# Tensor-engine end of the expert loop: the overflow blocks move out of the loop into an If/Else, and the last down product and closing combines become a shared `ending()`

A Trainium2 kernel in raw Bass, reviewed for correctness before it was run.

## The reference

~~~python
import math
import jax, jax.numpy as jnp
from jax import lax
import numpy as np
D_MODEL = 2048
BATCH = 1
SEQ = 256
DEPTH = 1
DEC_BATCH = 8
DEC_SEQ = 4
PAST_LEN = 1024
PAGE_SIZE = 128
MIX_WIDTH = D_MODEL
A_WIDTH = MIX_WIDTH // 2
A_GROUPS = 8
A_CH = A_WIDTH // A_GROUPS
A_CHUNK = 128
B_WIDTH = MIX_WIDTH - A_WIDTH
B_HEADS = 8
B_HEAD_DIM = B_WIDTH // B_HEADS
B_KV_HEADS = 2
B_GQA = B_HEADS // B_KV_HEADS
IDX_HEADS = 16
IDX_DIM = 64
TOPK_MAX = 256
Q_BLOCK = 128
REL_BUCKETS = 32
REL_MAX_DIST = 128
MEM_LEN = 256
MEM_HEADS = 4
MEM_HEAD_DIM = 128
MEM_WIDTH = MEM_HEADS * MEM_HEAD_DIM
N_GROUPS = 4
EXPERTS_PER_GROUP = 4
N_EXPERTS = N_GROUPS * EXPERTS_PER_GROUP
TOP_K_IN_GROUP = 2
EXPERT_FF = 512
EPS = 1e-6
IN_SIZES = (A_WIDTH, A_WIDTH, B_HEADS * B_HEAD_DIM, B_KV_HEADS * B_HEAD_DIM, B_KV_HEADS * B_HEAD_DIM, IDX_HEADS * IDX_DIM, IDX_DIM, IDX_HEADS)
IN_COLS = 2 * A_WIDTH + B_HEADS * B_HEAD_DIM + 2 * B_KV_HEADS * B_HEAD_DIM + IDX_HEADS * IDX_DIM + IDX_DIM + IDX_HEADS
kernel_name = 'hymba_gmlp_dsa_hmoe_decode_step'
def rms_norm(x, gain):
    xf = x.astype(jnp.float32)
    y = xf * lax.rsqrt(jnp.mean(xf * xf, axis=-1, keepdims=True) + EPS)
    return (y * gain.astype(jnp.float32)).astype(x.dtype)
def t5_bucket(dist):
    max_exact = REL_BUCKETS // 2
    d = jnp.maximum(dist, 0)
    ratio = jnp.log(jnp.maximum(d, 1).astype(jnp.float32) / max_exact) / math.log(REL_MAX_DIST / max_exact)
    large = jnp.minimum(max_exact + (ratio * (REL_BUCKETS - max_exact)).astype(jnp.int32), REL_BUCKETS - 1)
    return jnp.where(d < max_exact, d, large)
def gather_rows(rows, idx):
    return jax.vmap(lambda r, i: r[i])(rows, idx)
def project_mixer(n, w_in, a_vnorm, b_qnorm, b_knorm):
    B, T, _ = n.shape
    p = jnp.einsum('btd,dc->btc', n, w_in)
    offs = [int(o) for o in np.cumsum(IN_SIZES)[:-1]]
    a_u, a_v, b_q, b_k, b_v, i_q, i_k, i_w = jnp.split(p, offs, axis=-1)
    u = jax.nn.gelu(a_u, approximate=False)
    vn = rms_norm(jax.nn.gelu(a_v, approximate=False).reshape(B, T, A_GROUPS, A_CH), a_vnorm)
    q = rms_norm(b_q.reshape(B, T, B_HEADS, B_HEAD_DIM), b_qnorm)
    k = rms_norm(b_k.reshape(B, T, B_KV_HEADS, B_HEAD_DIM), b_knorm)
    v = b_v.reshape(B, T, B_KV_HEADS, B_HEAD_DIM)
    qi = i_q.reshape(B, T, IDX_HEADS, IDX_DIM)
    wi = i_w * (IDX_HEADS ** -0.5)
    return u, vn, q, k, v, qi, wi, i_k
def spatial_mix(vc, a_ws, a_b):
    P = vc.shape[2]
    ws = a_ws[:, :P, :P] * jnp.tril(jnp.ones((P, P), a_ws.dtype))
    return jnp.einsum('gts,bnsgc->bntgc', ws, vc) + a_b[:, :P].T[None, None, :, :, None]
def indexer_scores(qi, wi, ki):
    s = jnp.einsum('bqhd,bld->bqhl', qi, ki).astype(jnp.float32) * (IDX_DIM ** -0.5)
    return jnp.einsum('bqh,bqhl->bql', wi.astype(jnp.float32), jax.nn.relu(s))
def sparse_attend(q, k_sel, v_sel, rel_b, valid):
    B, Q, H, Dh = q.shape
    K = k_sel.shape[2]
    qg = q.reshape(B, Q, B_KV_HEADS, B_GQA, Dh)
    logits = jnp.einsum('bqkgd,bqskd->bqkgs', qg, k_sel).astype(jnp.float32) * (Dh ** -0.5)
    logits = logits + rel_b.astype(jnp.float32).reshape(B, Q, K, B_KV_HEADS, B_GQA).transpose(0, 1, 3, 4, 2)
    logits = jnp.where(valid[:, :, None, None, :], logits, -jnp.inf)
    p = jax.nn.softmax(logits, axis=-1).astype(v_sel.dtype)
    o = jnp.einsum('bqkgs,bqskd->bqkgd', p, v_sel)
    return o.reshape(B, Q, H * Dh)
def dsa_prompt(q, k, v, qi, wi, ki, rel_bias):
    B, T = q.shape[:2]
    topk = min(TOPK_MAX, T // 4)
    key_pos = jnp.arange(T)
    def block(i):
        s = i * Q_BLOCK
        qb = lax.dynamic_slice_in_dim(q, s, Q_BLOCK, axis=1)
        qib = lax.dynamic_slice_in_dim(qi, s, Q_BLOCK, axis=1)
        wib = lax.dynamic_slice_in_dim(wi, s, Q_BLOCK, axis=1)
        qpos = s + jnp.arange(Q_BLOCK)
        sc = indexer_scores(qib, wib, ki)
        sc = jnp.where(key_pos[None, None, :] <= qpos[None, :, None], sc, -jnp.inf)
        _, sel = lax.top_k(sc, topk)
        valid = sel <= qpos[None, :, None]
        rel_b = rel_bias[t5_bucket(qpos[None, :, None] - sel)]
        return sparse_attend(qb, gather_rows(k, sel), gather_rows(v, sel), rel_b, valid)
    out = lax.map(block, jnp.arange(T // Q_BLOCK))
    return out.transpose(1, 0, 2, 3).reshape(B, T, B_WIDTH)
def dsa_sample(q, k_new, v_new, qi, wi, ki_new, cache_k, cache_v, cache_idx_k, page_table, rel_bias):
    Bd, S = q.shape[:2]
    past = page_table.shape[1] * PAGE_SIZE
    n_keys = past + S
    topk = min(TOPK_MAX, n_keys // 4)
    ki_past = cache_idx_k[page_table].reshape(Bd, past, IDX_DIM)
    ki_all = jnp.concatenate([ki_past, ki_new.astype(ki_past.dtype)], axis=1)
    qpos = past + jnp.arange(S)
    sc = indexer_scores(qi, wi, ki_all)
    sc = jnp.where(jnp.arange(n_keys)[None, None, :] <= qpos[None, :, None], sc, -jnp.inf)
    _, sel = lax.top_k(sc, topk)
    valid = sel <= qpos[None, :, None]
    sp = jnp.minimum(sel, past - 1)
    phys = gather_rows(page_table, sp // PAGE_SIZE)
    off = sp % PAGE_SIZE
    sn = jnp.clip(sel - past, 0, S - 1)
    is_past = (sel < past)[..., None, None]
    k_sel = jnp.where(is_past, cache_k[phys, off], gather_rows(k_new, sn).astype(cache_k.dtype))
    v_sel = jnp.where(is_past, cache_v[phys, off], gather_rows(v_new, sn).astype(cache_v.dtype))
    rel_b = rel_bias[t5_bucket(qpos[None, :, None] - sel)]
    return sparse_attend(q, k_sel, v_sel, rel_b, valid)
def memory_kv(mem, mem_wk, mem_wv, mem_knorm):
    B, M, _ = mem.shape
    mk = rms_norm(jnp.einsum('bmd,dc->bmc', mem, mem_wk).reshape(B, M, MEM_HEADS, MEM_HEAD_DIM), mem_knorm)
    mv = jnp.einsum('bmd,dc->bmc', mem, mem_wv).reshape(B, M, MEM_HEADS, MEM_HEAD_DIM)
    return mk, mv
def memory_attend(n, mk, mv, mem_wq, mem_qnorm, mem_wo):
    B, T, _ = n.shape
    q = rms_norm(jnp.einsum('btd,dc->btc', n, mem_wq).reshape(B, T, MEM_HEADS, MEM_HEAD_DIM), mem_qnorm)
    logits = jnp.einsum('bthd,bmhd->bhtm', q, mk.astype(q.dtype)).astype(jnp.float32) * (MEM_HEAD_DIM ** -0.5)
    p = jax.nn.softmax(logits, axis=-1).astype(n.dtype)
    o = jnp.einsum('bhtm,bmhd->bthd', p, mv.astype(n.dtype)).reshape(B, T, MEM_WIDTH)
    return jnp.einsum('btc,cd->btd', o, mem_wo)
def hier_moe(n, w_group, b_group, w_router, b_router, w_gate, w_up, w_down):
    B, T, D = n.shape
    xf = n.reshape(B * T, D)
    g_prob = jax.nn.softmax((xf @ w_group + b_group).astype(jnp.float32), axis=-1)
    g_sel = jnp.argmax(g_prob, axis=-1)
    g_gate = jnp.take_along_axis(g_prob, g_sel[:, None], axis=1)
    e_logits = (xf @ w_router + b_router).astype(jnp.float32).reshape(-1, N_GROUPS, EXPERTS_PER_GROUP)
    e_logits = jnp.take_along_axis(e_logits, g_sel[:, None, None], axis=1)[:, 0]
    top_w, top_i = lax.top_k(jax.nn.softmax(e_logits, axis=-1), TOP_K_IN_GROUP)
    top_w = top_w / jnp.sum(top_w, axis=-1, keepdims=True) * g_gate
    expert_id = g_sel[:, None] * EXPERTS_PER_GROUP + top_i
    combine = jnp.einsum('nk,nke->ne', top_w, jax.nn.one_hot(expert_id, N_EXPERTS, dtype=jnp.float32)).astype(xf.dtype)
    y = jnp.zeros_like(xf)
    for e in range(N_EXPERTS):
        h = jax.nn.silu(xf @ w_gate[e]) * (xf @ w_up[e])
        y = y + combine[:, e:e + 1] * (h @ w_down[e])
    return y.reshape(B, T, D)
def post_mixer(h, mix, mk, mv, w_out, norm_mem, mem_wq, mem_qnorm, mem_wo, norm_ffn,
               w_group, b_group, w_router, b_router, w_gate, w_up, w_down):
    h = h + jnp.einsum('btc,cd->btd', mix, w_out)
    h = h + memory_attend(rms_norm(h, norm_mem), mk, mv, mem_wq, mem_qnorm, mem_wo)
    return h + hier_moe(rms_norm(h, norm_ffn), w_group, b_group, w_router, b_router, w_gate, w_up, w_down)
def setup_inputs(seed: int = 0) -> dict:
    key = jax.random.key(seed)
    ks = jax.random.split(key, 40)
    def nrm(i, shape, scale):
        return jax.random.normal(ks[i], shape, jnp.float32) * scale
    def gain(i, shape):
        return 1.0 + nrm(i, shape, 0.02)
    L = DEPTH
    n_pages = PAST_LEN // PAGE_SIZE
    n_pool = (DEC_BATCH * n_pages * 5 + 3) // 4
    perm = jax.random.permutation(ks[0], n_pool)
    page_table = perm[:DEC_BATCH * n_pages].reshape(DEC_BATCH, n_pages).astype(jnp.int32)
    return {
        'x_prompt': nrm(1, (BATCH, SEQ, D_MODEL), 1.0),
        'x_sample': nrm(2, (DEC_BATCH, DEC_SEQ, D_MODEL), 1.0),
        'cache_k': nrm(3, (L, n_pool, PAGE_SIZE, B_KV_HEADS, B_HEAD_DIM), 1.0),
        'cache_v': nrm(4, (L, n_pool, PAGE_SIZE, B_KV_HEADS, B_HEAD_DIM), 1.0),
        'cache_idx_k': nrm(5, (L, n_pool, PAGE_SIZE, IDX_DIM), 1.0),
        'cache_mem_k': nrm(6, (L, DEC_BATCH, MEM_LEN, MEM_HEADS, MEM_HEAD_DIM), 1.0),
        'cache_mem_v': nrm(7, (L, DEC_BATCH, MEM_LEN, MEM_HEADS, MEM_HEAD_DIM), 1.0),
        'page_table': page_table,
        'mem_prompt': nrm(8, (BATCH, MEM_LEN, D_MODEL), 1.0),
        'norm_mix': gain(9, (L, D_MODEL)),
        'w_in': nrm(10, (L, D_MODEL, IN_COLS), D_MODEL ** -0.5),
        'a_vnorm': gain(11, (L, A_GROUPS, A_CH)),
        'a_ws': nrm(12, (L, A_GROUPS, A_CHUNK, A_CHUNK), A_CHUNK ** -0.5),
        'a_b': gain(13, (L, A_GROUPS, A_CHUNK)),
        'b_qnorm': gain(14, (L, B_HEAD_DIM)),
        'b_knorm': gain(15, (L, B_HEAD_DIM)),
        'rel_bias': nrm(16, (REL_BUCKETS, B_HEADS), 0.5),
        'w_out': nrm(17, (L, MIX_WIDTH, D_MODEL), MIX_WIDTH ** -0.5),
        'norm_mem': gain(18, (L, D_MODEL)),
        'mem_wq': nrm(19, (L, D_MODEL, MEM_WIDTH), D_MODEL ** -0.5),
        'mem_wk': nrm(20, (L, D_MODEL, MEM_WIDTH), D_MODEL ** -0.5),
        'mem_wv': nrm(21, (L, D_MODEL, MEM_WIDTH), D_MODEL ** -0.5),
        'mem_qnorm': gain(22, (L, MEM_HEAD_DIM)),
        'mem_knorm': gain(23, (L, MEM_HEAD_DIM)),
        'mem_wo': nrm(24, (L, MEM_WIDTH, D_MODEL), MEM_WIDTH ** -0.5),
        'norm_ffn': gain(25, (L, D_MODEL)),
        'w_group': nrm(26, (L, D_MODEL, N_GROUPS), D_MODEL ** -0.5),
        'b_group': nrm(27, (L, N_GROUPS), 0.01),
        'w_router': nrm(28, (L, D_MODEL, N_EXPERTS), D_MODEL ** -0.5),
        'b_router': nrm(29, (L, N_EXPERTS), 0.01),
        'w_gate': nrm(30, (L, N_EXPERTS, D_MODEL, EXPERT_FF), D_MODEL ** -0.5),
        'w_up': nrm(31, (L, N_EXPERTS, D_MODEL, EXPERT_FF), D_MODEL ** -0.5),
        'w_down': nrm(32, (L, N_EXPERTS, EXPERT_FF, D_MODEL), EXPERT_FF ** -0.5),
    }
def reference(x_prompt, x_sample, cache_k, cache_v, cache_idx_k, cache_mem_k, cache_mem_v, page_table,
              mem_prompt, norm_mix, w_in, a_vnorm, a_ws, a_b, b_qnorm, b_knorm, rel_bias, w_out,
              norm_mem, mem_wq, mem_wk, mem_wv, mem_qnorm, mem_knorm, mem_wo, norm_ffn,
              w_group, b_group, w_router, b_router, w_gate, w_up, w_down):
    hp, hs = x_prompt, x_sample
    Bp, T, _ = x_prompt.shape
    Bd, S, _ = x_sample.shape
    k_p, v_p, ki_p, mk_p, mv_p, k_s, v_s, ki_s, cv_s = [], [], [], [], [], [], [], [], []
    for l in range(DEPTH):
        ffn_args = (w_out[l], norm_mem[l], mem_wq[l], mem_qnorm[l], mem_wo[l], norm_ffn[l],
                    w_group[l], b_group[l], w_router[l], b_router[l], w_gate[l], w_up[l], w_down[l])
        u, vn, q, k, v, qi, wi, ki = project_mixer(rms_norm(hp, norm_mix[l]), w_in[l], a_vnorm[l], b_qnorm[l], b_knorm[l])
        a_out = u * spatial_mix(vn.reshape(Bp, T // A_CHUNK, A_CHUNK, A_GROUPS, A_CH), a_ws[l], a_b[l]).reshape(Bp, T, A_WIDTH)
        b_out = dsa_prompt(q, k, v, qi, wi, ki, rel_bias)
        mk, mv = memory_kv(mem_prompt, mem_wk[l], mem_wv[l], mem_knorm[l])
        hp = post_mixer(hp, jnp.concatenate([a_out, b_out], axis=-1), mk, mv, *ffn_args)
        k_p.append(k); v_p.append(v); ki_p.append(ki); mk_p.append(mk); mv_p.append(mv)
        u, vn, q, k, v, qi, wi, ki = project_mixer(rms_norm(hs, norm_mix[l]), w_in[l], a_vnorm[l], b_qnorm[l], b_knorm[l])
        a_out = u * spatial_mix(vn[:, None], a_ws[l], a_b[l]).reshape(Bd, S, A_WIDTH)
        b_out = dsa_sample(q, k, v, qi, wi, ki, cache_k[l], cache_v[l], cache_idx_k[l], page_table, rel_bias)
        hs = post_mixer(hs, jnp.concatenate([a_out, b_out], axis=-1), cache_mem_k[l], cache_mem_v[l], *ffn_args)
        k_s.append(k); v_s.append(v); ki_s.append(ki); cv_s.append(vn)
    new_k_prompt = jnp.stack(k_p)
    new_v_prompt = jnp.stack(v_p)
    new_idx_k_prompt = jnp.stack(ki_p)
    new_mem_k_prompt = jnp.stack(mk_p)
    new_mem_v_prompt = jnp.stack(mv_p)
    new_k_sample = jnp.stack(k_s)
    new_v_sample = jnp.stack(v_s)
    new_idx_k_sample = jnp.stack(ki_s)
    new_chunk_v_sample = jnp.stack(cv_s)
    return (hp, hs, new_k_prompt, new_v_prompt, new_idx_k_prompt, new_mem_k_prompt, new_mem_v_prompt,
            new_k_sample, new_v_sample, new_idx_k_sample, new_chunk_v_sample)
_drawn_inputs = setup_inputs
def setup_inputs(seed=0):
    import zlib
    import numpy as np
    out = dict(_drawn_inputs(seed))
    spreads = {}
    factors = {'a_vnorm': 7.997,
     'a_b': 3.635,
     'b_qnorm': 8.0,
     'b_knorm': 2.815,
     'norm_mem': 21.775,
     'mem_qnorm': 22.837,
     'b_group': 25.898,
     'b_router': 32.635,
     'norm_ffn': 2.915}
    for name, (base, spread) in spreads.items():
        noise = np.random.default_rng([zlib.crc32(name.encode()), seed]).standard_normal(out[name].shape)
        drawn = base * np.exp(spread * noise) if base else spread * noise
        out[name] = __import__('jax').numpy.asarray(drawn.astype(out[name].dtype))
    for name, factor in factors.items():
        out[name] = (out[name] * factor).astype(out[name].dtype)
    return out
~~~

## The kernel before

This version passed the check below.

Parts that the change does not touch are left out, as marked.

~~~python
import numpy as np
import concourse.bass as bass
from concourse import mybir
from contextlib import ExitStack
F32 = mybir.dt.float32
I32 = mybir.dt.int32
U32 = mybir.dt.uint32
ALU = mybir.AluOpType
ACT = mybir.ActivationFunctionType
AX = mybir.AxisListType
D = 2048
T = 256
NB, NS = 8, 4
R = NB * NS
NT = T + R
KT = D // 128
EPS = 1e-6
PAST, PAGE = 1024, 128
NPAGE = PAST // PAGE
NKEY = PAST + NS
TOPK_P = 64
TOPK_S = 256
NEXP, FF = 16, 512
CAP = 64
NOVF = 8
STRIP = 32
NLIGHT = 5
NEARLY = 2
NFULL = NEXP - NLIGHT
PSTAR = NFULL - 1 + NEARLY
NBK = NFULL + (NLIGHT + 1) // 2
BSTAR = PSTAR - NEARLY // 2
NBLK = NBK + NOVF
EMPTY = 512
BIG = 1.0e30
TAKEN = -3.0e38
SCALE = 128.0 ** -0.5
ROWS = (128, 128, R)
CHUNKS = (9, 7, 8, 6, 4, 5, 2, 3, 0, 1)
TOPK_STEP = 9
# ... lines 41 to 46 left out
NCONST = _at
CONST_COLS["iota_t"] = (NCONST, NT)
BUCKET_COLS = NKEY + 384
# ... lines 50 to 54 left out
def shape_constants():
# ... lines 56 to 68 left out
    put("pick", np.concatenate([np.tile(np.eye(32, dtype=np.float32), (1, 8)), pick]))
# ... lines 70 to 93 left out
def decode_step(nc, consts, buckets, x_prompt, x_sample, cache_k, cache_v, cache_idx_k, cache_mem_k,
# ... lines 95 to 99 left out
    with ctx:
        def sb(name, w, dt=F32):
            return ctx.enter_context(nc.sbuf_tensor(name, [128, w], dt))
        def sem(name):
            return ctx.enter_context(nc.semaphore(name))
        def dram(name, shape, dt=F32):
            return nc.dram_tensor(name, shape, dt, kind="Internal").ap()
        SLOT = 2048
        NSLOT = 4
        MSLOT = 4096
# ... lines 110 to 133 left out
        X = sb("X", 6144)
# ... lines 135 to 139 left out
        NC = sb("NC", 2 * KT * NT)
# ... lines 141 to 144 left out
        C_ = NC[:, KT * NT:2 * KT * NT]
        mixT = C_[:, :].rearrange("p (k t) -> p k t", k=KT)
        memT = C_[:, 0:4096].rearrange("p (k t) -> p k t", k=KT)
        XNN = sb("XNN", 4400 + 2048)
        XN = XNN[:, 0:4400]
# ... lines 150 to 155 left out
        PB = XN[:, 0:2 * NKEY].rearrange("p (b k) -> p b k", b=2)
        PTs = XN[:, 2 * NKEY:2 * NKEY + 2304].rearrange("p (b k) -> p b k", b=2)
        bkt = XN[:, 0:BUCKET_COLS]
        NAT = XNN[:, 4400:6448]
        nat = NAT[:, :].rearrange("p (s t c) -> p s t c", s=2, t=2)
        natS = sb("natS", 256)
        SQ = sb("SQ", 1024)
# ... lines 163 to 186 left out
        PS = ctx.enter_context(nc.psum_tensor("PS", [128, 8, 512], F32))
# ... lines 188 to 191 left out
        def S(name):
            if name not in sems:
                sems[name] = ctx.enter_context(nc.semaphore(name))
# ... lines 195 to 198 left out
        ITEMS = [("in", c, win_v[:, :, c * 512:min(c * 512 + 512, w_in.shape[2])]) for c in CHUNKS[:6]]
# ... lines 200 to 203 left out
        ITEM_OF = {(k, c): n for n, (k, c, _) in enumerate(ITEMS)}
        NITEM = len(ITEMS)
        N_OUT, N_MQ = ITEM_OF["out", 0], ITEM_OF["mq", 0]
        GROUPS = {("in", 7): 3, ("in", 8): 3, ("in", 6): 2, ("in", 4): 3, ("in", 5): 3,
                  ("in", 0): 3, ("in", 1): 3, ("mk", 0): 2}
        AFTER = {n: ([("item", n - 1)] if ITEMS[n - 1][:2] in GROUPS else []) for n in range(1, N_OUT)}
# ... lines 210 to 215 left out
        INSIDE = {(4, 4 + u): [("pair", u)] for u in range(8)}
# ... lines 217 to 230 left out
        FOLDED = [n for n in range(NITEM) if ITEMS[n][0] == "in"]
        READERS = {("in", 9): 2, ("in", 6): 5, ("mk", 0): 1}
        RAW_ITEMS = (("in", 9), ("in", 7), ("in", 8))
        STEP_GROUPS = dict(index_weights=1, spatial_weights=3, spatial=5, memory_rows=8, bias_tables=3,
# ... lines 235 to 252 left out
        UNITS = [(t, h, 128 * (t + 1)) for t in range(2) for h in range(8)]
        W80 = XN[:, 0:80 * KT].rearrange("p (k n) -> p k n", k=KT)
        RELU = XN[:, 0:1024].rearrange("p (b k) -> p b k", b=2)
        RELS = XN[0:64, 2048:2048 + 2 * PAST].rearrange("p (b k) -> p b k", b=2)
        RELN = small[0:64, 320:352]
# ... lines 258 to 267 left out
        PN = sb("PN", 64)
# ... lines 269 to 287 left out
        PSF = PS[:, :, :].rearrange("p b n -> p (b n)")
# ... lines 289 to 292 left out
        UB = XN[:, 0:1024].rearrange("p (u k) -> p u k", u=4)
        PTU = XN[:, 3584:4096].rearrange("p (u c k) -> p u c k", u=2, c=2)
# ... lines 295 to 306 left out
        KEYCUT = ((0, 512), (512, 1024), (1024, NKEY))
        AXX = AX.X
        WHERE = (3, 4, 5, 2, 0, 1)
        ring_at = [ring[:, MSLOT * i:MSLOT * (i + 1)] for i in WHERE] + [XNN[:, 2352:2352 + MSLOT], NC[:, D:D + MSLOT]]
        ring_at.insert(4, nine[:, :])
        NRING = len(ring_at)
        gate_v, up_v = (w[0].rearrange("e (h p k) n -> e p h (k n)", h=2, p=128) for w in (w_gate, w_up))
        down_v = w_down[0].rearrange("e (p k) n -> e p (k n)", p=128)
        LOTS = [(w, h) for h in range(2) for w in (gate_v, up_v)] + [(down_v, q) for q in range(2)]
        NL = len(LOTS)
# ... lines 317 to 319 left out
        XT = C_[:, 1536:2560].rearrange("p (i h r) -> p i h r", i=8, h=2)
# ... lines 321 to 334 left out
        NCOMB, NCOMB_OV = 5, 6
        KEYS_WITH_Q = 9
        TOKENS = (0, 128, NT - 128)
        ROW0 = NBK * CAP
        LAST = [(t, x) for t in range(3) for x in range(2)]
        def sub_of(p):
            return p % 2
        def block_of(p):
            return p if p < NFULL - 1 else NFULL - 1 + (p - NFULL + 1) // 2 if p < PSTAR else BSTAR + (p - PSTAR) // 2 + (p > PSTAR)
        def hidden_of(p):
            return p + 1 + (p > PSTAR)
        def strips_before(p):
# ... lines 347 to 349 left out
        COMBINED_IN = {p: p - 1 for p in range(1, NFULL)}
# ... lines 351 to 358 left out
        MU = len(UNITS)
        UNITS_M = [(t, h, 256) for t in range(2) for h in range(4)]
        NLOT = NEXP * NL
        HELD = [(NLOT - 2 + i) % NRING for i in range(2)]
        SPARE = [i for i in range(NRING) if i not in HELD][:NL]
        FREED = NLOT + NRING - 2
        NCOMB_IN = NCOMB * (NBK - 1)
# ... lines 366 to 406 left out
        def _(sp):
# ... lines 408 to 436 left out
            for e in range(NEXP):
# ... lines 438 to 442 left out
                for i, (wv, part) in enumerate(LOTS):
# ... lines 444 to 447 left out
                    if lot == 7:
                        sp.wait_ge(S("xg_in0"), 16)
                    sp.dma_start(ring_at[lot % NRING], lot_of(wv, expert, part)).then_inc(S(f"moe_in{lot % NRING}"), 16)
            sp.wait_ge(S("route_ready"), 1)
            nov = sp.value_load(ids_nov, min_val=0, max_val=NOVF)
            sp.wait_ge(S("moe_free"), FREED)
            with sp.Fori(0, NOVF) as b:
                with sp.If(b < nov):
                    e = sp.value_load(ids[0:1, bass.ds(b + 91, 1)], min_val=0, max_val=NEXP - 1)
                    for i, (wv, part) in enumerate(LOTS):
                        sp.wait_ge(S("moe_free"), b * NL + (FREED - NL + i + 1))
                        sp.dma_start(ring_at[SPARE[i]], lot_of(wv, e, part)).then_inc(S(f"moe_in{SPARE[i]}"), 16)
            for n, (t, x) in enumerate(LAST):
                sp.wait_ge(S("y_ready"), n + 1)
                y, row = (y_prompt, t * 128) if t < 2 else (y_sample, 0)
                sp.dma_start(bass.AP(y.tensor, row * D + 512 * x, [[D, ROWS[t]], [1024, 2], [1, 512]]),
                             hx[0:ROWS[t], t, :].rearrange("p (h x c) -> p h x c", h=2, x=2)[:, :, x, :])\
                    .then_inc(S("y_stored"), 16)
            sp.wait_ge(S("y_stored"), 16 * len(LAST))
        @block.gpsimd
        def _(pool):
# ... lines 469 to 518 left out
            for b in range(NBK):
                if b == 1:
                    pool.wait_ge(S("xg_in0"), 16)
                if b >= 2:
                    pool.wait_ge(S("xt_ready"), b - 1)
                block_rows(b, b % 2, f"xg_in{b % 2}")
            pool.wait_ge(S("route_ready"), 1)
            nov = pool.value_load(ids_nov, min_val=0, max_val=NOVF)
            for b in range(NOVF):
                with pool.If(nov > b):
                    pool.wait_ge(S("xt_ready"), NBK + b)
                    block_rows(NBK + b, 1, "ov_x")
        @block.tensor
        def _(pe):
# ... lines 533 to 693 left out
            def own_score(u):
# ... lines 695 to 699 left out
                mm(PS[:, 5, 256 * (u % 2):256 * (u % 2) + nk], qT[:, h, t * 128:t * 128 + 128], kT[:, h // 4, 0:nk],
                   start=True, stop=True).then_inc(S("unit_s"), 1)
            def own_probs(u):
                nk = UNITS[u][2]
# ... lines 704 to 894 left out
            for q in range(4):
                next_slot()
                pe.wait_ge(S("h_laid"), 4 * q + 4)
                for h in range(4):
# ... lines 899 to 906 left out
                    if (q, h) == (1, 2):
# ... lines 908 to 912 left out
                        mm(PS[:, 5, 2:2 + R], cc("ones"), sq_sum[:, T:NT], start=True, stop=False)
                        mm(PS[:, 5, 2:2 + R], cc("ones"), sq_tmp[:, T:NT], start=False, stop=True).then_inc(S("h_sums"), 1)
                    if q == 3 and 0 < h < 3:
                        query_sums(h - 1)
# ... lines 917 to 988 left out
            pe.nop().then_inc(S("moe_free"), 2)
            pe.wait_ge(S("unit_o_free"), len(UNITS_M))
            pe.nop().then_inc(S("moe_free"), 1)
            pe.wait_ge(S("m_laid"), 2)
# ... lines 993 to 1056 left out
            slot_table(4, NBLK, 3 * NBLK).then_inc(S("tab_sum"), 1)
            def rows_t(k):
                for i in range(8):
                    put = tr if i else mm
# ... lines 1061 to 1074 left out
            def combine_step(k, s):
                if s == 0:
# ... lines 1077 to 1080 left out
                    else:
                        pe.wait_ge(S("y_strips"), 4 * (k - NFULL + 2 - (k > BSTAR)))
                if NCOMB * k + s:
                    pe.wait_ge(S("comb_free"), NCOMB * k + s)
                combine(k % 2, s, 6).then_inc(S("comb"), 1)
            def combine_over(b, s):
                if s == 0:
                    pe.wait_ge(S("y_out_psum"), b + (NFULL + 1))
                pe.wait_ge(S("comb_free"), b * NCOMB_OV + (NCOMB_IN + s))
                for half in range(2):
                    rows = slice(64 * half, 64 * half + 64)
                    last = mm(PS[:, 6 + half, :], slot_w[rows, 0, TOKENS[s // 2]:TOKENS[s // 2] + 128],
                              ysb[rows, 0, 512 * (s % 2):512 * (s % 2) + 512], start=True, stop=True)
                last.then_inc(S("comb"), 1)
            def lots_of(landed, g):
                return [landed(2 * g + half).rearrange("p (k n) -> p k n", k=8) for half in range(2)]
            def full_products(x, weights, kt):
                for half in range(2):
                    last = mm(PS[64 * half:64 * half + 64, 2, :], x[:, kt % 8, kt // 8, :], weights[half][:, kt % 8, :],
                              start=kt == 0, stop=kt == KT - 1)
                    yield last
            def strip_products(x, sub, bank, weights, kt):
                for c in range(4):
                    last = mm(PS[32 * c:32 * c + 32, bank, 0:256], x[:, kt % 8, kt // 8, STRIP * sub:STRIP * sub + STRIP],
                              weights[c // 2][:, kt % 8, 256 * (c % 2):256 * (c % 2) + 256], start=kt == 0, stop=kt == KT - 1)
                    yield last
            def gate_up(landed, between):
                for kt in range(KT):
                    if kt % 3 == 2:
# ... lines 1110 to 1112 left out
                    for last in full_products(XT, weights, kt):
                        if kt % 8 == 7:
                            last.then_inc(S("moe_free"), 1)
            def star_gate_up(landed, between):
                for g in range(2):
                    weights = lots_of(landed, g)
# ... lines 1119 to 1123 left out
                    for kt in range(8 * g, 8 * g + 8):
                        for c, last in enumerate(strip_products(XT2, 0, 3, weights, kt)):
                            if kt % 8 == 7 and c % 2:
                                last.then_inc(S("moe_free"), 1)
            def light_gate_up(x, sub, landed, between):
                for kt in range(KT):
                    if kt % 3 == 2:
# ... lines 1131 to 1143 left out
            def strip_down(bank, w, f):
# ... lines 1145 to 1147 left out
                return last
            def last_combine(t, x, banks):
                for half in range(2):
                    rows = slice(64 * half, 64 * half + 64)
                    last = mm(PS[0:ROWS[t], banks + half, :], slot_w[rows, (NBK - 1) % 2, t * 128:t * 128 + ROWS[t]],
                              ysb[rows, (NBK - 1) % 2, 512 * x:512 * x + 512], start=True, stop=True)
                last.then_inc(S("last_comb"), 1)
            def hidden_t(bank=3):
                for f in range(4):
                    put = tr if f else mm
                    last = put(PS[:, bank, 64 * f:64 * f + 64], hid[64:128, f:FF:4], cst[64:128, 64:128])
                return last
            def down_products(bank, w, f):
# ... lines 1161 to 1164 left out
                return last
            def down(landed, bank=4):
                for q in range(2):
                    w = landed(4 + q).rearrange("p (f n) -> p f n", f=2)
                    for f in range(2 * q, 2 * q + 2):
                        last = down_products(bank, w, f)
                    last.then_inc(S("moe_free"), 1)
            def star_down(landed):
                for q in range(2):
                    w = landed(4 + q).rearrange("p (f n) -> p f n", f=2)
                    for f in range(2 * q, 2 * q + 2):
                        down_products(4, w, f)
                    for f in range(2 * q, 2 * q + 2):
                        last = strip_down(1, w, f)
                    last.then_inc(S("moe_free"), 1)
            def light_down(bank, landed, done):
                for q in range(2):
                    w = landed(4 + q).rearrange("p (f n) -> p f n", f=2)
                    for f in range(2 * q, 2 * q + 2):
                        last = strip_down(bank, w, f)
                    done(last, q)
            def lots_at(p):
                def landed(i):
                    lot = NL * p + i
                    pe.wait_ge(S(f"moe_in{lot % NRING}"), 16 * (lot // NRING + 1))
                    return ring_at[lot % NRING]
                return landed
            def block_rows_t(b):
                pe.wait_ge(S(f"xg_in{b % 2}"), 16 * (b // 2 + 1))
                if b:
                    pe.wait_ge(S("xt_laid"), b)
                rows_t(b % 2).then_inc(S("xt_ready"), 1)
            keep_clock(5)
            block_rows_t(0)
            def gap(p):
                return lambda s: combine_step(COMBINED_IN[p], s) if p in COMBINED_IN and s < 4 else None
            for p in range(NEXP):
                b, sub = block_of(p), sub_of(p)
                if p == PSTAR:
                    pe.wait_ge(S("xt_laid"), BSTAR + 2)
                    star_gate_up(lots_at(p), gap(p))
                    pe.wait_ge(S("hidden"), PSTAR + 1)
                    hidden_t(2).then_inc(S("ht_ready"), 1)
                    combine_step(COMBINED_IN[p], 4)
                    pe.wait_ge(S("hidden"), PSTAR + 2)
                    strip_hidden_t(hid_star).then_inc(S("ht_ready"), 1)
                    pe.wait_ge(S("ht_laid"), PSTAR + 2)
                    star_down(lots_at(p))
                    continue
                pe.wait_ge(S("xt_laid"), b + 1)
                if p < NFULL - 1:
                    gate_up(lots_at(p), gap(p))
                    block_rows_t(p + 1)
                    pe.wait_ge(S("hidden"), p + 1)
                    hidden_t().then_inc(S("ht_ready"), 1)
                    if p:
                        combine_step(p - 1, 4)
                    pe.wait_ge(S("ht_laid"), p + 1)
                    if p:
                        pe.wait_ge(S("y_out_psum"), p)
                    down(lots_at(p))
                    continue
                light_gate_up(rows_of(b), sub, lots_at(p), gap(p))
                if sub and b + 1 < NBK:
                    pe.wait_ge(S("y_strips"), strips_before(p))
                    block_rows_t(b + 1)
                pe.wait_ge(S("hidden"), hidden_of(p))
                strip_hidden_t(hid).then_inc(S("ht_ready"), 1)
                if b + 1 == BSTAR and sub:
                    block_rows_t(BSTAR + 1)
                if p in COMBINED_IN:
                    combine_step(COMBINED_IN[p], 4)
                if p == NEXP - 1:
                    pe.wait_ge(S("route_ready"), 1)
                    pe.wait_ge(S("comb_free"), NCOMB_IN)
                    nov = pe.value_load(ids_nov, min_val=0, max_val=NOVF)
                    with pe.If(nov > 0):
                        with pe.Fori(0, NOVF) as o:
                            with pe.If(o < nov):
                                def landed(i):
                                    lots = len(range(SPARE[i], NLOT, NRING))
                                    pe.wait_ge(S(f"moe_in{SPARE[i]}"), o * 16 + 16 * (lots + 1))
                                    return ring_at[SPARE[i]]
                                pe.wait_ge(S("ov_x"), o * 16 + 16)
                                rows_t(1).then_inc(S("xt_ready"), 1)
                                pe.wait_ge(S("xt_laid"), o + (NBK + 1))
                                gate_up(landed, lambda s: None)
                                pe.wait_ge(S("hidden"), o + (NEXP + 2))
                                hidden_t(2).then_inc(S("ht_ready"), 1)
                                pe.wait_ge(S("ht_laid"), o + (NEXP + 2))
                                down(landed, 0)
                                for s in range(NCOMB_OV):
                                    combine_over(o, s)
                                pe.wait_ge(S("comb_free"), o * NCOMB_OV + (NCOMB_IN + NCOMB_OV))
                pe.wait_ge(S("ht_laid"), hidden_of(p))
                if p < NEXP - 1:
                    light_down(4 + sub, lots_at(p), lambda last, q: last.then_inc(S("moe_free"), 1))
                else:
                    light_down(4 + sub, lots_at(p), lambda last, q: last.then_inc(S("y_last"), 1))
            pe.wait_ge(S("y_strips"), 2 * (NLIGHT + 1))
            for n, (t, x) in enumerate(LAST[:4]):
                last_combine(t, x, 2 * n)
            pe.wait_ge(S("y_ready"), 1)
            for half in range(2):
                rows = slice(64 * half, 64 * half + 64)
                for x in range(2):
                    last = mm(PS[32 * x:32 * x + 32, half, :], slot_w[rows, (NBK - 1) % 2, T:NT],
                              ysb[rows, (NBK - 1) % 2, 512 * x:512 * x + 512], start=True, stop=True)
            last.then_inc(S("last_comb"), 1)
        @block.scalar
        def _(act):
            A = nc.scalar.activation
            own = Chain(act, "act_step")
            misc = [0]
            act.dma_start(ident, consts[:, 0:128]).then_inc(S("ident_in"), 16)
            for i, g in enumerate((norm_mix, norm_mem, norm_ffn, norm_mix)):
                act.dma_start(gain_rows[16 * i:16 * i + 16, :], g[0].rearrange("(k p) -> k p", p=128)).then_inc(S("gain_in"), 16)
            act.dma_start(gcol[:, 48:64].rearrange("p (h k) -> p h k", h=2),
                          norm_ffn[0].rearrange("(h p k) -> p h k", h=2, p=128)).then_inc(S("gcol_in"), 16)
            def row_squares():
                for t in range(2):
                    act.wait_ge(S(f"x_in{t}"), 16)
                    if t:
                        act.wait_ge(S("rowsq"), t)
                    A(nT_[:, 0:D], hx[:, t, :], ACT.Square, accum_out=xss[:, t:t + 1]).then_inc(S("rowsq"), 1)
                for t in range(1, 3):
                    for q in range(4):
                        act.wait_ge(S("xr_ready"), 4 * t + q + 1)
                        rows = PS[:, (4 * t + q) % 8, :].rearrange("p (k t) -> p k t", k=4)[:, :, 0:ROWS[t]]
                        A(xT[:, 4 * q:4 * q + 4, t * 128:t * 128 + ROWS[t]], rows, ACT.Copy).then_inc(S("x_laid_a"), 1)
            def take():
                n = misc[0]
                misc[0] += 1
                act.wait_ge(S("misc_ready"), n + 1)
                return PS[:, 6 + n % 2, :]
            def gave(last):
                last.then_inc(S("misc_free"), 1)
            def evacuate(n):
                kind, c, _ = ITEMS[n]
                b, ps = n % 2, 3 * (n % 2)
                act.wait_ge(S("ring_free"), 4 * (n + 1))
                if n >= 2:
                    before = ITEMS[n - 2][:2]
                    if before in READERS:
                        act.wait_ge(S(f"stored_{before[0]}{before[1]}"), 16 * READERS[before])
                    if before in (("in", 2), ("in", 3)):
                        item_normed(act, n - 2)
                fn = ACT.Gelu if kind == "in" and c < 4 else ACT.Copy
                width = ITEMS[n][2].shape[2]
                if n == 1:
                    act.wait_ge(S("acc_out"), 1)
                if n and n in FOLDED:
                    A(spart, PS[:, strip_bank(n), :], ACT.Copy).then_inc(S("part"), 1)
                if n == 0:
# ... lines 1319 to 1346 left out
            def item_layout(n):
                kind, c, _ = ITEMS[n]
                if (kind, c) == ("in", 6):
                    gave(A(kT.rearrange("p h t -> p (h t)"), take(), ACT.Copy))
                    gave(A(kTs[:, 0:64], take()[:, 0:64], ACT.Copy))
                    return
                rows = {"mk": lambda: mkTv,
                        "in": lambda: (qiT[:, 4 * (c - 7):4 * (c - 7) + 4, :] if c in (7, 8) else
                                       qT[:, 4 * (c - 4):4 * (c - 4) + 4, :] if c in (4, 5) else
# ... lines 1356 to 1479 left out
            for c in range(2):
                for j in range(4):
                    act.dma_start(abS[32 * j:32 * j + 32, c:c + 1],
                                  bass.AP(a_b.tensor, 512 * c + 128 * j, [[0, 8], [1, 4], [1, 1]])).then_inc(S("ws_in"), 16)
                    act.dma_start(wsS[32 * j:32 * j + 32, 4 * c:4 * c + 4],
                                  bass.AP(a_ws.tensor, (4 * c + j) * 128 * 128, [[0, 8], [128, 4], [1, 4]])).then_inc(S("ws_in"), 16)
            act.dma_start(abP[:, 0:8], a_b[0].rearrange("g t -> t g"), allow_slow_non_contiguous=True).then_inc(S("ws_in"), 16)
            steps = dict(index_weights=index_weights, spatial_weights=spatial_weights, memory_rows=memory_rows, bias_tables=bias_tables)
            inside["spatial"] = spatial
# ... lines 1489 to 1618 left out
            def full_silu(p):
                at = 2 * NBLK + block_of(p)
                act.wait_ge(S("moe_free"), NL * p + NRING + 4)
                A(sg[64:128, :], PS[0:64, 2, :], ACT.Silu, scale=tabF[0:64, at:at + 1]).then_inc(S("silu"), 1)
            def full_hidden(p, bank):
                act.wait_ge(S("ht_ready"), p + 1)
                A(hT, PS[:, bank, 0:256].rearrange("p (f r) -> p f r", f=4), ACT.Copy).then_inc(S("ht_laid"), 1)
            def strip_hidden(n):
                act.wait_ge(S("ht_ready"), n)
                A(hTs, PS[:, 3, 0:4 * STRIP].rearrange("p (f r) -> p f r", f=4), ACT.Copy).then_inc(S("ht_laid"), 1)
            def strip_rows(b, sub, bank):
                act.wait_ge(S("comb"), NCOMB * (b - 1))
                for x in range(2):
                    last = A(ysb[64 + STRIP * sub:64 + STRIP * sub + STRIP, b % 2, 512 * x:512 * x + 512],
                             PS[64 + 32 * x:96 + 32 * x, bank, :], ACT.Copy)
                last.then_inc(S("y_strips"), 1)
            for p in range(NEXP):
                b, sub = block_of(p), sub_of(p)
# ... lines 1637 to 1639 left out
                elif p == PSTAR:
# ... lines 1641 to 1644 left out
                    strip_hidden(PSTAR + 2)
                    act.wait_ge(S("moe_free"), NL * p + NRING + NL)
                    strip_rows(BSTAR + 1, 0, 1)
                else:
                    act.wait_ge(S("moe_free"), NL * p + NRING + 4)
                    A(sg[64:128, 0:256], PS[0:64, 2, 0:256], ACT.Silu,
                      scale=strips[0:64, sub, b + 1 - NFULL:b + 2 - NFULL]).then_inc(S("silu"), 1)
                    strip_hidden(hidden_of(p))
                    if p < NEXP - 1:
                        act.wait_ge(S("moe_free"), NL * p + NRING + NL)
                        strip_rows(b, sub, 4 + sub)
            act.wait_ge(S("route_ready"), 1)
            nov = act.value_load(ids_nov, min_val=0, max_val=NOVF)
            with act.Fori(0, NOVF) as b:
                with act.If(b < nov):
                    act.wait_ge(S("moe_free"), b * NL + (FREED + 4))
                    act.wait_ge(S("ov_rs"), b + 1)
                    A(sg[64:128, :], PS[0:64, 2, :], ACT.Silu, scale=over_rs[0:64, :]).then_inc(S("silu"), 1)
                    act.wait_ge(S("ht_ready"), b + (NEXP + 2))
                    A(hT, PS[:, 2, 0:256].rearrange("p (f r) -> p f r", f=4), ACT.Copy).then_inc(S("ht_laid"), 1)
            act.wait_ge(S("y_last"), 2)
            strip_rows(NBK - 1, 1, 5)
            for name, count in stored:
                act.wait_ge(S(name), count)
        @block.vector
        def _(dve):
            V = nc.vector
# ... lines 1672 to 1674 left out
            TT, TS, STT = V.tensor_tensor, V.tensor_scalar, V.scalar_tensor_tensor
# ... lines 1676 to 1683 left out
            def first_rows():
# ... lines 1685 to 1708 left out
                TT(spart[0:80, 0:NT], spart[0:80, 0:NT], PS[0:80, 6, 0:NT], ALU.mult).then_inc(S("part"), 1)
            def group_norm(x, g, count, gain, out=None):
                sq = SQ[:, 0:count * 128].rearrange("p (g d) -> p g d", g=count)
                own(TT(sq, x, x, ALU.mult))
# ... lines 1713 to 1766 left out
            own(V.tensor_reduce(gsum[:, 0:8], pages, AXX, ALU.add))
            TS(gidx, gsum[:, 0:8], 16.0, cc("sub"), ALU.mult, ALU.add).then_inc(S("gidx_ready"), 1)
            dve.wait_ge(S("rel_in"), 16)
            TT(relX.rearrange("p (h q) -> p h q", h=8), bc(relR, 2, [128, 8, 4]),
# ... lines 1771 to 1822 left out
            def own_unit(u):
# ... lines 1824 to 1830 left out
                own(TT(buf, buf, workP[:, t, 0:nk], ALU.add))
                V.tensor_reduce(st_neg[:, u % 4:u % 4 + 1], buf, AXX, ALU.max, negate=True).then_inc(S("unit_max"), 1)
                dve.wait_ge(S("unit_exp"), u + 1)
                own(V.reciprocal(st_inv[:, u % 4:u % 4 + 1], st_sum[:, u % 4:u % 4 + 1]))
                TS(buf, buf, st_inv[:, u % 4:u % 4 + 1], None, ALU.mult).then_inc(S("unit_normed"), 1)
            def first_keys():
                for g in range(8):
# ... lines 1838 to 1863 left out
            def sample_max(x):
                dve.wait_ge(S("s_logits"), x + 1)
                V.tensor_reduce(st_neg[:, x:x + 1], PSF[:, 1536 * x:1536 * x + NKEY], AXX, ALU.max, negate=True).then_inc(S("s_max"), 1)
            def sample_probs(x):
                dve.wait_ge(S("s_exp"), x + 1)
# ... lines 1869 to 1907 left out
            for h in range(4):
                dve.wait_ge(S("q_squared"), h + 1)
                TS(mqTv[:, h, :], PS[:, h, 0:NT], qcol, None, ALU.mult).then_inc(S("q_laid"), 1)
            def by_row(out, x, rs):
                own(TT(out[:, 0:8].rearrange("p (t h) -> p t h", t=2), x[:, 0:8].rearrange("p (t h) -> p t h", t=2),
# ... lines 1913 to 1928 left out
            def mem_sample_max():
                dve.wait_ge(S("m_qk"), 1)
                V.tensor_reduce(rx[:, 0:1], PS[:, 6, 0:256], AXX, ALU.max, negate=True).then_inc(S("m_max"), 1)
            def mem_sample_norm():
                dve.wait_ge(S("m_exp"), 1)
                own(V.reciprocal(rx[:, 2:3], rx[:, 1:2]))
                TS(PBm, PBm, rx[:, 2:3], None, ALU.mult).then_inc(S("m_probs"), 1)
            for u in range(len(UNITS_M) + 1):
                if u < len(UNITS_M):
# ... lines 1938 to 1948 left out
                if v >= 0:
                    at = slice(v % 4, v % 4 + 1)
                    dve.wait_ge(S("unit_exp"), MU + v + 1)
                    own(V.reciprocal(st_inv[:, at], st_sum[:, at]))
                    TS(SQv[:, v % 4, :], SQv[:, v % 4, :], st_inv[:, at], None, ALU.mult).then_inc(S("unit_normed"), 1)
                if u == 3:
                    mem_sample_max()
# ... lines 1956 to 1959 left out
            own(TT(sooner, bc(cc("iota_e")[:, 0:4], 1, [128, 4, 4]), bc(cc("iota_e")[:, 0:4], 2, [128, 4, 4]), ALU.is_lt))
            dve.wait_ge(S("unit_pt"), len(UNITS_M))
            own(TT(lower, bc(cc("iota_e"), 1, [128, 16, 16]), bc(cc("iota_e"), 2, [128, 16, 16]), ALU.is_lt))
            own(TS(caps, cc("iota_e")[:, 0:4], float(CAP), None, ALU.mult))
# ... lines 1964 to 1988 left out
            own(chosen(AS[:, 0:2, :], slice(0, 2), 128, 1.0, ALU.is_le))
            chosen(AS[0:R, 2:3, :], slice(2, 3), R, 1.0, ALU.is_le).then_inc(S("picked"), 1)
            for i in range(2):
                own(chosen(AA3[:, 3 * i:3 * i + 3, :], slice(0, 3), 128, float(i), ALU.is_equal))
# ... lines 1993 to 2070 left out
            def combined(k, steps):
                for s in steps:
                    dve.wait_ge(S("comb"), NCOMB * k + s + 1)
                    add_rows(s).then_inc(S("comb_free"), 1)
            def lay_rows(x=XT):
                return TT(x, PSF[:, 0:1024].rearrange("p (i h r) -> p i h r", i=8, h=2), gain_x, ALU.mult)
            dve.wait_ge(S("gcol_in"), 16)
            dve.wait_ge(S("xt_ready"), 1)
            lay_rows().then_inc(S("xt_laid"), 1)
            own(TT(upto, under, extra, ALU.add))
            own(V.tensor_copy(ids_nov, upto[0:1, 15:16]))
# ... lines 2082 to 2086 left out
            own(V.tensor_reduce(r_own, lo, AXX, ALU.add))
            V.tensor_copy(ids_exp, r_own).then_inc(S("route_ready"), 1)
            for sub in range(2):
                for c in range(4):
# ... lines 2091 to 2095 left out
            def full_hidden(p):
                dve.wait_ge(S("silu"), p + 1)
                at = 2 * NBLK + block_of(p)
                STT(hid[64:128, :], PS[64:128, 2, :], tabF[64:128, at:at + 1], sg[64:128, :],
                    ALU.mult, ALU.mult).then_inc(S("hidden"), 1)
            def full_rows(p):
                dve.wait_ge(S("moe_free"), NL * p + NRING + NL)
                V.tensor_copy(ysb[:, block_of(p) % 2, :], PSF[:, 2048:3072]).then_inc(S("y_out_psum"), 1)
            def strip_rows(b, sub, bank):
                for x in range(2):
                    last = V.tensor_copy(ysb[STRIP * sub:STRIP * sub + STRIP, b % 2, 512 * x:512 * x + 512],
                                         PS[32 * x:32 * x + 32, bank, :])
                last.then_inc(S("y_strips"), 1)
            def next_rows(b, x):
                dve.wait_ge(S("xt_ready"), b + 1)
                lay_rows(x).then_inc(S("xt_laid"), 1)
            for p in range(NEXP):
                b, sub = block_of(p), sub_of(p)
# ... lines 2114 to 2123 left out
                elif p == PSTAR:
                    full_hidden(p)
                    dve.wait_ge(S("silu"), PSTAR + 2)
                    STT(hid_star[64:128, :], PS[64:128, 3, 0:256], strips[64:128, 0, BSTAR + 2 - NFULL:BSTAR + 3 - NFULL],
                        sg_star[64:128, :], ALU.mult, ALU.mult).then_inc(S("hidden"), 1)
                    combined(COMBINED_IN[p], (4,))
                    full_rows(p)
                    strip_rows(BSTAR + 1, 0, 1)
                else:
                    dve.wait_ge(S("silu"), hidden_of(p))
                    STT(hid[64:128, 0:256], PS[64:128, 2, 0:256], strips[64:128, sub, b + 1 - NFULL:b + 2 - NFULL],
                        sg[64:128, 0:256], ALU.mult, ALU.mult).then_inc(S("hidden"), 1)
                    if sub and b + 1 < NBK:
                        next_rows(b + 1, rows_of(b + 1))
# ... lines 2138 to 2141 left out
                    if p < NEXP - 1:
                        dve.wait_ge(S("moe_free"), NL * p + NRING + NL)
                        strip_rows(b, sub, 4 + sub)
            nov = dve.value_load(ids_nov, min_val=0, max_val=NOVF)
            with dve.Fori(0, NOVF) as b:
                with dve.If(b < nov):
                    dve.wait_ge(S("xt_ready"), b + (NBK + 1))
                    lay_rows().then_inc(S("xt_laid"), 1)
                    slot_weights(0, tabF[:, bass.ds(b + NBK, 1)], tabF[:, bass.ds(b + (NBLK + NBK), 1)])
                    TS(over_rs, cc("ones")[:, 0:1], tabF[:, bass.ds(b + (2 * NBLK + NBK), 1)], None, ALU.mult).then_inc(S("ov_rs"), 1)
                    dve.wait_ge(S("silu"), b + (NEXP + 2))
                    STT(hid[64:128, :], PS[64:128, 2, :], over_rs[64:128, :], sg[64:128, :], ALU.mult, ALU.mult)\
                        .then_inc(S("hidden"), 1)
                    dve.wait_ge(S("moe_free"), b * NL + (FREED + NL))
                    V.tensor_copy(ysb[:, 0, :], PSF[:, 0:1024]).then_inc(S("y_out_psum"), 1)
                    for s in range(NCOMB_OV):
                        dve.wait_ge(S("comb"), b * NCOMB_OV + (NCOMB_IN + s + 1))
                        if s < 4:
                            last = add_rows(s)
                        else:
                            out = hx[0:R, 2, :].rearrange("p (h x c) -> p h x c", h=2, x=2)[:, :, s - 4, :]
                            last = TT(out, out, PS[96:128, 6:8, :], ALU.add)
                        last.then_inc(S("comb_free"), 1)
            dve.wait_ge(S("y_last"), 2)
            strip_rows(NBK - 1, 1, 5)
            for n, (t, x) in enumerate(LAST):
                dve.wait_ge(S("last_comb"), min(n, 4) + 1)
                out = hx[0:ROWS[t], t, :].rearrange("p (h x c) -> p h x c", h=2, x=2)[:, :, x, :]
                rows = PS[:, 2 * n:2 * n + 2, :] if t < 2 else PS[32 * x:32 * x + 32, 0:2, :]
                TT(out, out, rows, ALU.add).then_inc(S("y_ready"), 1)
_INS = ['x_prompt', 'x_sample', 'cache_k', 'cache_v', 'cache_idx_k', 'cache_mem_k', 'cache_mem_v', 'page_table',
        'mem_prompt', 'norm_mix', 'w_in', 'a_vnorm', 'a_ws', 'a_b', 'b_qnorm', 'b_knorm', 'rel_bias', 'w_out',
        'norm_mem', 'mem_wq', 'mem_wk', 'mem_wv', 'mem_qnorm', 'mem_knorm', 'mem_wo', 'norm_ffn', 'w_group',
        'b_group', 'w_router', 'b_router', 'w_gate', 'w_up', 'w_down']
_OUTS = [(1, T, D), (NB, NS, D), (1, 1, T, 2, 128), (1, 1, T, 2, 128), (1, 1, T, 64), (1, 1, 256, 4, 128),
         (1, 1, 256, 4, 128), (1, NB, NS, 2, 128), (1, NB, NS, 2, 128), (1, NB, NS, 64), (1, NB, NS, 8, 128)]
def kernel(**inputs):
# ... lines 2179 to 2187 left out
    args = [nc.dram_tensor(n, a.shape, _mybir.dt.from_np(a.dtype), kind="ExternalInput").ap()
            for n, a in arrays.items()]
    for i, shape in enumerate(_OUTS):
        args.append(nc.dram_tensor(f"out_{i}", shape, F32, kind="ExternalOutput").ap())
# ... lines 2192 to 2195 left out
~~~

## The change

The tail of the expert phase is restructured so that the common case, in which no token overflows its expert block, runs straight on. The overflow count is loaded once after the loop. With `nov < 1` the tensor engine goes directly to the last light expert's down product and the closing combine. Otherwise it first runs the overflow blocks and then the same code, which is factored into `ending()` and emitted in both branches.

~~~diff
--- before.py
+++ after.py
@@ -1233,45 +1233,44 @@
                 if b + 1 == BSTAR and sub:
                     block_rows_t(BSTAR + 1)
                 if p in COMBINED_IN:
                     combine_step(COMBINED_IN[p], 4)
-                if p == NEXP - 1:
-                    pe.wait_ge(S("route_ready"), 1)
-                    pe.wait_ge(S("comb_free"), NCOMB_IN)
-                    nov = pe.value_load(ids_nov, min_val=0, max_val=NOVF)
-                    with pe.If(nov > 0):
-                        with pe.Fori(0, NOVF) as o:
-                            with pe.If(o < nov):
-                                def landed(i):
-                                    lots = len(range(SPARE[i], NLOT, NRING))
-                                    pe.wait_ge(S(f"moe_in{SPARE[i]}"), o * 16 + 16 * (lots + 1))
-                                    return ring_at[SPARE[i]]
-                                pe.wait_ge(S("ov_x"), o * 16 + 16)
-                                rows_t(1).then_inc(S("xt_ready"), 1)
-                                pe.wait_ge(S("xt_laid"), o + (NBK + 1))
-                                gate_up(landed, lambda s: None)
-                                pe.wait_ge(S("hidden"), o + (NEXP + 2))
-                                hidden_t(2).then_inc(S("ht_ready"), 1)
-                                pe.wait_ge(S("ht_laid"), o + (NEXP + 2))
-                                down(landed, 0)
-                                for s in range(NCOMB_OV):
-                                    combine_over(o, s)
-                                pe.wait_ge(S("comb_free"), o * NCOMB_OV + (NCOMB_IN + NCOMB_OV))
-                pe.wait_ge(S("ht_laid"), hidden_of(p))
                 if p < NEXP - 1:
+                    pe.wait_ge(S("ht_laid"), hidden_of(p))
                     light_down(4 + sub, lots_at(p), lambda last, q: last.then_inc(S("moe_free"), 1))
-                else:
-                    light_down(4 + sub, lots_at(p), lambda last, q: last.then_inc(S("y_last"), 1))
-            pe.wait_ge(S("y_strips"), 2 * (NLIGHT + 1))
-            for n, (t, x) in enumerate(LAST[:4]):
-                last_combine(t, x, 2 * n)
-            pe.wait_ge(S("y_ready"), 1)
-            for half in range(2):
-                rows = slice(64 * half, 64 * half + 64)
-                for x in range(2):
-                    last = mm(PS[32 * x:32 * x + 32, half, :], slot_w[rows, (NBK - 1) % 2, T:NT],
-                              ysb[rows, (NBK - 1) % 2, 512 * x:512 * x + 512], start=True, stop=True)
-            last.then_inc(S("last_comb"), 1)
+            def ending():
+                pe.wait_ge(S("ht_laid"), NEXP + 1)
+                light_down(4 + sub_of(NEXP - 1), lots_at(NEXP - 1), lambda last, q: last.then_inc(S("y_last"), 1))
+                for half in range(2):
+                    rows = slice(64 * half, 64 * half + 64)
+                    for x in range(2):
+                        last = mm(PS[32 * x:32 * x + 32, half, :], slot_w[rows, (NBK - 1) % 2, T:NT],
+                                  ysb[rows, (NBK - 1) % 2, 512 * x:512 * x + 512], start=True, stop=True)
+                last.then_inc(S("last_comb"), 1)
+            pe.wait_ge(S("route_ready"), 1)
+            pe.wait_ge(S("comb_free"), NCOMB_IN)
+            nov = pe.value_load(ids_nov, min_val=0, max_val=NOVF)
+            with pe.If(nov < 1):
+                ending()
+            with pe.Else():
+                with pe.Fori(0, NOVF) as o:
+                    with pe.If(o < nov):
+                        def landed(i):
+                            lots = len(range(SPARE[i], NLOT, NRING))
+                            pe.wait_ge(S(f"moe_in{SPARE[i]}"), o * 16 + 16 * (lots + 1))
+                            return ring_at[SPARE[i]]
+                        pe.wait_ge(S("ov_x"), o * 16 + 16)
+                        rows_t(1).then_inc(S("xt_ready"), 1)
+                        pe.wait_ge(S("xt_laid"), o + (NBK + 1))
+                        gate_up(landed, lambda s: None)
+                        pe.wait_ge(S("hidden"), o + (NEXP + 2))
+                        hidden_t(2).then_inc(S("ht_ready"), 1)
+                        pe.wait_ge(S("ht_laid"), o + (NEXP + 2))
+                        down(landed, 0)
+                        for s in range(NCOMB_OV):
+                            combine_over(o, s)
+                        pe.wait_ge(S("comb_free"), o * NCOMB_OV + (NCOMB_IN + NCOMB_OV))
+                ending()
         @block.scalar
         def _(act):
             A = nc.scalar.activation
             own = Chain(act, "act_step")
~~~

## The check

The check is the build for the chip, then a run in the instruction-level simulator with its race detector on. The run must end, and the outputs must be finite and agree with the reference within bounds. The ways it can end:

A. it passes
B. a data race: two accesses to the same memory (SBUF, PSUM or DRAM) that nothing orders, a PSUM bank conflict among them
C. a semaphore race: a wait that different increments can meet, or an increment or clear that is not ordered with a wait and can change what the wait sees
D. deadlock or hang: instructions wait on each other for ever, whether the build finds the cycle, the simulator stops, or the run times out
E. NaN or inf turns up in an output or on the way
F. wrong values: finite, but they differ from the reference by more than the check allows
G. a read of memory that was never written or still holds another tile's data, or an access out of bounds
H. the build refuses the kernel: no space, an operand or instruction that the hardware rules do not allow, or a check of the builder such as low-precision accumulation
I. the chip stops the program with an error

## The review, before the run

**`ysb`, the last strip (least trust).** The closing matmuls read `ysb[rows, (NBK - 1) % 2, 512 * x:512 * x + 512]`. NBK = 11 + 3 = 14, so this is slot 1, partitions 0–63 and then 64–127.

The last strip goes into the same slot. The vector and scalar engines each wait for `y_last` >= 2 and run `strip_rows(NBK - 1, 1, 5)`. They write partitions 32–63 and 96–127, columns 0–1023, from bank 5.

Both `y_last` increments come from `light_down` inside `ending()`. The old code then held the tensor engine with `pe.wait_ge(S("y_strips"), 2 * (NLIGHT + 1))`, that is 12. That line is gone.

Now the matmuls follow `light_down` in tensor-engine order with no wait between them. The strip copies are released by the last `light_down` matmul and nothing else. The reads and the two engines' writes of the same bytes are therefore unordered.

They also overlap in time, because the copies start as soon as `y_last` reaches 2, while four 512-column matmuls are being issued. Even if the read wins cleanly, it takes an older block's rows.

The sub-0 strip of block 13 is safe. The vector engine writes it before the `hidden` increment of p = 15 and the scalar engine before its `ht_laid` increment. The tensor engine waits for both.

**`last_comb` count.** The loop `for n, (t, x) in enumerate(LAST[:4])` with `last_combine(t, x, 2 * n)` has also been dropped. It gave four increments. `ending()` now gives one, and only one branch runs.

The unchanged vector code waits `min(n, 4) + 1`, so 1, 2, 3, 4, 5, 5. It passes n = 0 and then waits for 2 for ever. The sync engine stops at `y_ready` >= 2. This is a certain hang if the run gets that far, but it comes after the strip copies.

**n = 0 values.** With `last_comb` = 1 the vector engine adds `PS[:, 0:2, :]` over 128 partitions to prompt rows. Those banks hold sample combines on partitions 0–63 and old data on 64–127. The values would be wrong, but the run does not reach a comparison.

**Banks 0 and 1.** The last `lay_rows` reads are covered by the `xt_laid` waits. In the overflow case `combine_over` waits for `y_out_psum`, which covers the copy out of these banks. The dropped `y_ready` wait protected the first `last_combine`'s banks, which no `last_combine` fills any more. No separate conflict was found here; bank 5 is not touched by the closing matmuls.

**Overflow branch.** The body is the old one, with the same offsets on `moe_in`, `ov_x`, `xt_laid`, `hidden`, `ht_laid` and `comb_free`. It uses `ysb` slot 0 and the `SPARE` ring slots, so the last expert's held lots survive. `hidden_of(15)` = 17 = NEXP + 1, so the wait moved into `ending()` is unchanged. When overflow blocks run, `ht_laid` is already past 17, as before.

**`lots_at` in two branches.** The waits are thresholds on `moe_in` and consume nothing, so emitting them twice is harmless. `moe_free` is not incremented by the last expert, as before.

**Order of overflow against p = 15.** `strip_hidden_t` of the last expert is still issued before the overflow block. Bank 3 and `hTs` are not used by the overflow path, which transposes into bank 2 and fills `hT`. This is unchanged.

**Build.** `pe.Else()` directly follows its `If`. No other line in view uses an engine-level `Else`, which leaves some doubt about the spelling. Shapes, partitions and dtypes of the matmuls are unchanged.

**What comes first.** The unordered `ysb` accesses happen right after the last down product. The starved `last_comb` wait shows only once every engine has stalled. A detector that stops at the access reports the race; one that reports only at the end would leave the hang in front.

A: 1%, B: 63%, C: 2%, D: 24%, E: 0.5%, F: 1%, G: 1%, H: 7%, I: 0.5%

Forecast: B

## The result

The version failed with a data race.

~~~text
RaceCondition: Single-core race (core 0)
WRITE(XNN) without proper synchronization with prior op READ(XNN) which is PE instruction #3246, but this WRITE is only synchronized with PE instructions through #3245.
Prior Instruction I-5087 :  PE Matmult out=[dt.float32@PS_set:[[4096, 32], [1, 512]]] in=[dt.float32@XNN_set+1024:[[6448, 64], [1, 512]], dt.float32@NC_set+8992:[[9216, 64], [1, 32]]] start_tensor_calc=True stop_tensor_calc=True tile_size=(64, 32) tile_position=(0, 0) 
Current Instruction I-7996 : DVE TensorCopy wait:S[y_last]>=2 out=[dt.float32@XNN_set+207360:[[6448, 32], [1, 512]]] in=[dt.float32@PS_set+2560:[[4096, 32], [1, 512]]] 
~~~

## The repair

A later version passed the same check. Against the failing version:

~~~diff
--- before.py
+++ after.py
@@ -1234,18 +1234,22 @@
                     block_rows_t(BSTAR + 1)
                 if p in COMBINED_IN:
                     combine_step(COMBINED_IN[p], 4)
                 if p < NEXP - 1:
                     pe.wait_ge(S("ht_laid"), hidden_of(p))
                     light_down(4 + sub, lots_at(p), lambda last, q: last.then_inc(S("moe_free"), 1))
             def ending():
                 pe.wait_ge(S("ht_laid"), NEXP + 1)
                 light_down(4 + sub_of(NEXP - 1), lots_at(NEXP - 1), lambda last, q: last.then_inc(S("y_last"), 1))
+                pe.wait_ge(S("y_strips"), 2 * (NLIGHT + 1))
+                for n, (t, x) in enumerate(LAST[:4]):
+                    last_combine(t, x, 2 * n)
+                pe.wait_ge(S("y_ready"), 1)
                 for half in range(2):
                     rows = slice(64 * half, 64 * half + 64)
                     for x in range(2):
                         last = mm(PS[32 * x:32 * x + 32, half, :], slot_w[rows, (NBK - 1) % 2, T:NT],
                                   ysb[rows, (NBK - 1) % 2, 512 * x:512 * x + 512], start=True, stop=True)
                 last.then_inc(S("last_comb"), 1)
             pe.wait_ge(S("route_ready"), 1)
             pe.wait_ge(S("comb_free"), NCOMB_IN)
             nov = pe.value_load(ids_nov, min_val=0, max_val=NOVF)
~~~

## Why

**The fault.** The change moved the last down product and the sample combine into `ending()`, but did not carry over the lines that stood between them. After `light_down(...)` with `last.then_inc(S("y_last"), 1)`, the next thing the tensor engine issues is `mm(PS[32 * x:32 * x + 32, half, :], ...)`. The old code had `pe.wait_ge(S("y_strips"), 2 * (NLIGHT + 1))` in between, then four `last_combine` calls and `pe.wait_ge(S("y_ready"), 1)`.

**Who writes and who reads.** The closing matmuls read `ysb[rows, (NBK - 1) % 2, ...]`. NBK = 11 + 3 = 14, so this is slot 1. The strip of the last expert is written into the same slot by `strip_rows(NBK - 1, 1, 5)` on the vector and scalar engines, each after `wait_ge(S("y_last"), 2)`.

So `y_last` orders those copies after the down product, and nothing orders them against the closing matmuls.

**The message, decoded.**
- The prior matmul writes `PS_set` at offset 0, 32 partitions by 512 columns. This is half 0, x 0 of the closing loop.
- It reads `XNN_set+1024` over 64 partitions, that is partitions 0–63, columns 1024–1535. That fits slot 1, x 0, with slots of 1024 columns.
- The copy writes `XNN_set+207360`. 32 × 6448 = 206336, and the remainder is 1024, so it covers partitions 32–63 from column 1024. `STRIP * sub` is 32 × 1.
- The copy's source is `PS_set+2560`, which is 5 × 512: bank 5, the third argument of the call.

The overlap is partitions 32–63, columns 1024–1535.

The copy waits for `y_last` >= 2. The second increment is on the last matmul of `light_down`. The tool says that the write is synchronized through #3245 and that the read is #3246. That fits the last down matmul and the first closing matmul, issued with no wait between.

The tool recorded the read first. In that order the matmul takes, in partitions 32–63, what the slot held before. By `block_of`, that is block 11 (BSTAR), which `full_rows` had copied to all 128 partitions.

**A second fault behind it.** `last_comb` receives one increment where the vector engine waits for 1, 2, 3, 4, 5, 5. In code order the vector engine does the strip copies, passes n = 0, then waits at n = 1 for `last_comb` >= 2. The tensor engine has by then finished `ending()` and has no increment left. The sync engine waits for `y_ready` >= 2. This would be a hang, but it lies after the copy that was reported. It was not seen in a run.

**The repair.** `pe.wait_ge(S("y_strips"), 2 * (NLIGHT + 1))` removes the race. Six strips exist (p = 10 to 15), each copied by two engines, which makes 12. Before `ending()` only 10 can be counted. The last two are the copies that `y_last` releases. The reads now come after both writers, with the right data, so this is a cure and not a silenced check.

The `last_combine` loop has nothing to do with the reported race. It restores the prompt rows' contribution of the last block and the four missing `last_comb` increments.

`pe.wait_ge(S("y_ready"), 1)` guards banks 0 and 1, which the first `last_combine` fills and the closing matmuls write again. It became necessary only with that loop.

The repair was run as a whole; no part of it was run alone.

**Not settled.** `ending()` is emitted in both branches. The message does not say which copy ran, and the fault is the same in either. The scalar engine's copy to partitions 96–127 should race with the half 1 reads in the same way, but the tool stopped at the vector copy.

## On a chip

It would do harm on a chip too. The Trainium skill's big-picture page says engines run in parallel, synchronize only through semaphores, and that unsynced access to shared memory is a real hazard, so the matmuls could read an older block's rows and give wrong sample combines. By the code's own count of `last_comb`, the program would then also hang.

## The review in hindsight

The review named the cause and the letter. The deciding step was to look at what had stood between the last down product and the closing matmuls, and to find that `pe.wait_ge(S("y_strips"), 2 * (NLIGHT + 1))` "is gone". It then placed the strip copies at partitions 32–63 and 96–127 of slot 1, released "by the last `light_down` matmul and nothing else". The tool's addresses confirm the slot, partitions 32–63 and bank 5; the scalar engine's partitions 96–127 do not appear in the message.

It also counted `last_comb` at one against five and put the resulting hang after the strip copies. That order is why B and not D came first.

It showed the sub-0 strip of block 13 to be safe through `hidden` and `ht_laid`, so only the last strip was left open. One sentence was too broad: "`moe_free` is not incremented by the last expert" holds for its down product, but its gate and up products must increment it, since the scalar engine waits for `NL * p + NRING + 4` at p = 15 too. This did not bear on the forecast.

## What to carry to other kernels

When a program's tail is moved into a helper or a branch, list every wait and every increment of the old tail and find each one again in the new. A lost wait can show as a race on the buffer it guarded, and a lost increment can starve a waiter on another engine. A semaphore that releases a writer does not order that writer against reads that the releasing engine issues afterwards; reads that must see its data need a wait that proves the writer complete, such as one on the writer's own increment.
